# A change to a kernel

A Trainium2 kernel in raw Bass. Each change is traced through the code before it is run; then its result is given, and at the end why.

## The inputs

From the reference program:

~~~python
D_MODEL = 1024
BATCH = 1
SEQ = 256
DEPTH = 4
HEAD_DIM = 64
ROT_DIM = HEAD_DIM // 4
ROPE_THETA = 500000.0
N_MIXERS = 3
A_HEADS = D_MODEL // HEAD_DIM
A_KV_HEADS = 4
A_WINDOW = 128
WIN_BLK = 128
B_HEADS = D_MODEL // HEAD_DIM
B_GROUPS = ((128, 1), (512, 4), (2048, 16))
C_HEADS = D_MODEL // HEAD_DIM
MOBA_BLOCK = 256
MOBA_TOPK = 3
MOBA_QCHUNK = 16
D_FF = ((8 * D_MODEL + 3 * 256 - 1) // (3 * 256)) * 256
DN_ALPHA = (2 * DEPTH) ** 0.25
DN_BETA = (8 * DEPTH) ** -0.25
LN_EPS = 1e-5
NEG = -1e30
DEPTH_2 = 2
MEM_TOKENS = 256
N_BRANCH = 4
BRANCH_DIM = 512
CONV_DIM = 512
CONV_WIDTH = 3
DSA_HEADS = 8
DSA_HEAD_DIM = 64
IDX_HEADS = 8
IDX_DIM = 64
TOPK_MAX = 256
Q_BLOCK = 128
HG_HEADS = 4
HG_DK = 128
HG_DV = 128
HG_CHUNK = 64
MEM_HEADS = 4
MEM_HEAD_DIM = 128
ROT_DIM_2 = DSA_HEAD_DIM // 4
FFN_DIM = ((8 * D_MODEL // 3 + 255) // 256) * 256
EPS = 1e-6
IN_COLS = sum(SPLIT_SIZES)
_drawn_inputs = setup_inputs
def setup_inputs(seed=0):
    out = dict(first_inputs(seed))
    for name, value in second_inputs(seed + 1).items():
        if name != "x":
            out[name + "_2"] = value
    return out
def setup_inputs(seed=0):
    import zlib
    import numpy as np
    out = dict(_drawn_inputs(seed))
    spreads = {}
    factors = {'a_b_qkv': 2.876,
     'a_sinks': 5.562,
     'dsa_q_norm_2': 8.0,
     'dsa_k_norm_2': 8.0,
     'hgrn_lower_bounds_2': 4.111,
     'hgrn_out_norm_2': 5.581,
     'mem_norm_2': 8.0,
     'mem_q_norm_2': 8.0,
     'mem_k_norm_2': 8.0,
     'norm_ffn_2': 2.752}
    for name, (base, spread) in spreads.items():
        noise = np.random.default_rng([zlib.crc32(name.encode()), seed]).standard_normal(out[name].shape)
        drawn = base * np.exp(spread * noise) if base else spread * noise
        out[name] = __import__('jax').numpy.asarray(drawn.astype(out[name].dtype))
    for name, factor in factors.items():
        out[name] = (out[name] * factor).astype(out[name].dtype)
    return out
~~~

## The kernel

This version passes the check below. Parts that the changes do not touch are left out, as marked.

~~~python
from contextlib import ExitStack
import concourse.bass as bass
from concourse import mybir
import numpy as np
F32 = mybir.dt.float32
F32R = mybir.dt.float32r
I32 = mybir.dt.int32
ALU = mybir.AluOpType
ACT = mybir.ActivationFunctionType
AX = mybir.AxisListType
P = 128
SEQ, D = 256, 1024
T = SEQ // P
KC = D // P
NW = 512
FF = 2816
FN = NW // 2
FJ = FF // FN
BY_COLUMNS = range(2, FJ - 1)
SLOTS = 3
HD, ROT = 64, 16
HALF = ROT // 2
THETA = 500000.0
DEPTH, DEPTH2 = 4, 2
# ... lines 25 to 27 left out
BY = -HD ** -0.5
# ... lines 29 to 40 left out
PI_IN = 3.1415925
# ... lines 42 to 46 left out
    def did(self, ins):
        ins.then_inc(self.sem, 1)
        self.n += 1
    def settle(self, but=0):
# ... lines 51 to 53 left out
        self.first, self.rest, self.count = first, rest, count
# ... lines 55 to 57 left out
def build(nc, x_in, positions, ln_g, ln_b, a_w_qkv, a_b_qkv, a_sinks, a_w_o, a_b_o, b_w_qkv, b_w_o, c_w_qkv, c_w_o,
# ... lines 59 to 61 left out
    with ctx:
# ... lines 63 to 68 left out
        raw = sb("raw", [P, SLOTS, KC * NW])
        wlo = nc.alloc_sbuf_tensor_at("wlo", [P, SLOTS, KC * NW], F32R, offset=-(-rope_at // 32) * 32 + 128)
        whi = sb("whi", [P, SLOTS, KC * NW], F32R)
# ... lines 72 to 83 left out
        pts = sb("pts", [P, 2, 768])
# ... lines 85 to 89 left out
        AREA = 9 * 1024
        dn_off = -(-nc.sbuf_base // 32) * 32
        arena = sb("arena", [P, AREA])
# ... lines 93 to 106 left out
        dlo = nc.alloc_sbuf_tensor_at("dlo", [P, 2, 2, D], F32R, offset=dn_off)
        dhi_at = {(0, 0): dn_off + 16 * D, (0, 1): dn_off + 20 * D, (1, 0): dn_off + 24 * D, (1, 1): sm_at + 4 * D}
# ... lines 109 to 122 stand in the diff
        silu_g = tok[:, 1].rearrange("p t c -> p (t c)")[:, 0:T * FN].rearrange("p (t f) -> p t f", t=T)
# ... lines 124 to 130 left out
        HSTATE = [blk(0)[:, 0:512], blk(0)[:, 512:1024], blk(2)[:, 0:512]]
# ... lines 132 to 137 left out
        banks = {n: ctx.enter_context(nc.psum_tensor(f"bank_{n}", [P, 512], F32))
                 for n in ("L0", "L1", "S0", "S1", "T0", "T1", "O0", "O1")}
        LB, SB, TB, OB = (["L0", "L1"], ["S0", "S1"], ["T0", "T1"], ["O0", "O1"])
        QB = SB + LB
        ACC = [["S0", "S1"], ["O0", "O1"]]
        UB = LB + TB
        raw_full = [[sem(f"raw_full{q}_{h}") for h in range(2)] for q in range(SLOTS)]
        hi_done, lo_done = sem("hi_done"), sem("lo_done")
        pool_hi = sem("pool_hi")
        lin_done = sem("lin_done")
        aev, dev = sem("act_evacuated"), sem("dve_evacuated")
        draw_full = [sem("draw_full0"), sem("draw_full1")]
        dhi_done, dlo_done = sem("dhi_done"), sem("dlo_done")
        down_done = sem("down_done")
        sum_done, half_done = sem("sum_done"), sem("half_done")
        gate_summed, silu_done, h_done = sem("gate_summed"), sem("silu_done"), sem("hidden_done")
        tp_done = sem("transposed")
        thi_done, tlo_done = sem("thi_done"), sem("tlo_done")
        turn_done = sem("turn_done")
# ... lines 157 to 160 left out
        pt_done, pt_act_done, rl_done = sem("pt_done"), sem("pt_act_done"), sem("rl_done")
        pv_done, o_done = sem("pv_done"), sem("o_done")
        var_done, rstd_done = sem("var_done"), sem("rstd_done")
        x_ready = sem("x_ready")
        in_full, out_full = [sem("in_full0"), sem("in_full1")], sem("out_full")
        loaded, sinks_full, late_loaded = sem("loaded"), sem("sinks_full"), sem("late_loaded")
        gb_full, rows_full = sem("gb_full"), sem("rows_full")
# ... lines 168 to 176 left out
        chunks = []
        lin_at, fin, early = {}, {}, {}
        hi_by_pool = set()
        n = dict(lin=0, part=0, w=0, d=0, aev=0, dev=0, tp=0, sg=0, turn=0, rope=0, seg=0, unit=0, pv=0, o=0, stat=0, ffn=0, gb=0,
                 xr=0, h=0, ttr=0, p=0, sc=0, sc2=0, pt=0, pta=0, nb=0, rel=0, conv=0, hga=0, hgd=0, hgp=0, sel=0, inn=0, gs=0)
        def add(kind, **kw):
            st = dict(kind=kind, at=dict(n), deferred=False, **kw)
            stages.append(st)
            return st
# ... lines 186 to 188 left out
        def split(src, ready, dst, nkc=KC, inside=False, rest=None):
# ... lines 190 to 200 left out
        def renorm(norm, dst, alpha, lhs=None, weights=None, bias=False, begun=None):
# ... lines 202 to 226 left out
        def linear(lhs, loads, ncols, evac, nkc=KC, turned=False, func=ACT.Copy, narrow=None, after=(),
                   into=LB, mid=None, inside=None, inside_at=3, **kw):
            st = add("linear", lhs=lhs, ncols=ncols, nkc=nkc, turned=turned, evac=evac, w=n["w"], mid=mid, inside=inside,
                     func=func, narrow=narrow, after=after, into=into, inside_at=inside_at, skip=0, c0=0, whole=ncols,
                     within=None, between=None, **kw)
            chunks.append((loads, nkc, ncols))
            for t in range(T):
                finishes(n["w"], t, t == T - 1)
            n["w"] += 1
            if evac in ("act",):
                n["aev"] += 2
            else:
                n["dev"] += 2
            return st
# ... lines 241 to 249 left out
        def column_fills(lhs, loads, dsts, after, into):
            w, cs, both = n["w"], NW // 2, []
# ... lines 252 to 258 stand in the diff
                n["aev"] += 2
# ... lines 260 to 262 left out
        def pair(lhs, loads, evac, kws, apart=False):
# ... lines 264 to 281 left out
        def turn(src, ready, dst, nb_=4, by=1.0):
            st = add("turn", src=src, ready=ready, dst=dst, nb=nb_, by=by)
            n["tp"] += T
            n["turn"] += T
            return st
        def turn_within(late, src, ready, dst, nb_=4, by=1.0):
            st = turn(src, ready, dst, nb_, by)
            st["kind"], late["within"] = "turn_within", st
        def turn_inside(src, ready, dst, by=1.0):
            st = add("turn_inside", src=src, ready=ready, dst=dst, nb=4, by=by)
            n["turn"] += T
            return st
        def part(st, first, last):
            add("part", of=st, first=first, last=last)
            st["skip"] = last
        def rope(buf, nh, table, after, inside=False):
            st = add("rope_inside" if inside else "rope", buf=buf, nh=nh, table=table, after=after)
            n["rope"] += 1
            if inside:
                return st, (rope_done, n["rope"])
            return (rope_done, n["rope"])
        def headnorm(buf, nh, hd, gain, after, gate=None):
# ... lines 304 to 307 left out
        def attention(units, ready, first, behind, lead=2, in_twos=False, fill=(), ps=sm, rounds=(), shared=False, left=0, lows=None, highs=None, turned=None):
# ... lines 309 to 345 left out
            if turned:
                for g in range(4):
                    turned["at_tp"][g] = n["tp"]
                    turned["when"][g] = (o_done, n["o"] + (g + 1) * len(units) // 4)
                    n["tp"] += 1
            n["unit"] += len(units)
# ... lines 352 to 357 stand in the diff
        def across(dst, per, place, at):
# ... lines 359 to 361 left out
        def paired(pairs, first, qb, ps_at, pts_at, to, fill=(), turns=(), ropes=(), splits=(), parts=(), late_low=False):
            at_turns, to["late_low"] = dict(turns), late_low
            st = add("paired", pairs=pairs, first=first, qb=qb, fill=[q for q, _ in fill], turns=at_turns,
                     ropes=dict(ropes), splits=splits, parts=parts, to=to, out=None, rest=None)
# ... lines 366 to 398 left out
            for j in range(len(pairs) + 2):
# ... lines 400 to 403 left out
                if j in at_turns:
                    at_turns[j]["at"]["tp"] = n["tp"]
                    n["tp"] += T
# ... lines 407 to 421 stand in the diff
                u["ends"] = ps
# ... lines 423 to 432 stand in the diff
            second[0], last_ffn[0] = None, st
# ... lines 434 to 478 left out
        x_is = (in_full[1], 16)
        lhs = rows_of(x, [(in_full[t], 16) for t in range(T)])
# ... lines 481 to 483 left out
        for i in range(DEPTH):
            kind, j = i % 3, i // 3
            if kind == 0:
# ... lines 487 to 494 stand in the diff
                    return [(0, cols(a_w_qkv[j], c * NW, (c + 1) * NW))]
                tks = [next_tok(), next_tok()]
# ... lines 497 to 501 left out
# ... lines 502 to 516 stand in the diff
                    for t in range(T):
                        m, nk = causal(1, t)
                        rows.append(([(m, [(head_ap(qT, h, t * P, t * P + P),
                                            kT[HD * (h % 2):HD * (h % 2) + HD, kv, 0:nk], nk)])],
                                     [vv[:, s, kv * HD:kv * HD + HD] for s in range(nk // P)]))
# ... lines 522 to 532 stand in the diff
                kT = [blk(3 + g).rearrange("p (h s) -> p h s", s=SEQ) for g in range(3)]
                vv = [blk(6 + g).rearrange("p (t c) -> p t c", t=T) for g in range(3)]
# ... lines 535 to 540 left out
                for half in range(2):
# ... lines 542 to 555 left out
                    for which, g in todo:
# ... lines 557 to 559 left out
                            add("exp_table")
# ... lines 561 to 567 stand in the diff
                        if which < 2:
                            ok = rope(b_heads(dst), 8, 0, done)
# ... lines 570 to 593 left out
                    if half == 0:
# ... lines 595 to 602 left out
                        paired(pairs, first, to=to[0], fill=[(st, (0, 1, 2)), (early_[0], (2, 4, 6)), (early_[1], (6, 8, 9))],
                               ropes={7: q_rope}, turns={9: q_turn}, late_low=True,
                               splits={0: (w1, (0,)), 1: (w1, (1,)), 3: (w1 + 1, (0,)), 4: (w1 + 1, (1,)), 6: (w1 + 2, (0,)),
                                       8: (w1 + 2, (1,))},
                               **banked)
# ... lines 608 to 618 stand in the diff
                qT = blk(0, 2048).rearrange("p (h s) -> p h s", s=SEQ)
                kT = blk(2, 2048).rearrange("p (h s) -> p h s", s=SEQ)
                vv = blk(4, 2048).rearrange("p (t c) -> p t c", t=T)
# ... lines 622 to 652 left out
                for h0 in range(0, 16, 2):
                    two = []
                    for h in (h0, h0 + 1):
# ... lines 656 to 660 left out
                        two.append(dict(rows=rows, sink=None, needs=qk_ok if h >= 8 else None,
                                        needs_v=v_ok[h // 8] if h % 8 == 0 else None))
                    pairs.append(two)
# ... lines 664 to 674 stand in the diff
                sgs = [q["sg"] + g + 1 for q in to for g in range(len(q["dst"])) for _ in range(KC // (len(to) * len(q["dst"])))]
# ... lines 676 to 678 left out
            x_is = (x_ready, n["xr"])
# ... lines 680 to 685 stand in the diff
                x_is = (x_ready, n["xr"])
# ... lines 687 to 694 left out
        for l in range(DEPTH2):
# ... lines 696 to 785 left out
            for h in range(8):
# ... lines 787 to 791 left out
                                 [dvv[:, s, :] for s in range(t + 1)]))
# ... lines 793 to 799 stand in the diff
            add("conv", l=l, after=conv_in)
# ... lines 801 to 861 left out
        full, count = [], [0] * SLOTS
        for w, (loads, _, _) in enumerate(chunks):
            count[w % SLOTS] += 16 * (2 if loads[0] == "ffn" else len(loads))
            full.append(count[w % SLOTS])
        hi_at, made = {}, [0, 0]
# ... lines 867 to 870 left out
        def wide(buf, w, nkc, ncols):
            return buf[:, w % SLOTS, 0:nkc * ncols].rearrange("p (k n) -> p k n", n=ncols)
# ... lines 873 to 876 left out
        def filled(fill, i, steps, left=0):
            per, total = T * KC, T * KC * len(fill) - left
# ... lines 879 to 884 stand in the diff
            a, m, b = st["span"]
            def upto(q):
                first, second = (min(max((q - u) / (v - u), 0), 1) for u, v in ((a, m), (m, b)))
                return st["skip"] + int((KC - st["skip"]) * first) + int(KC * second)
            return [upto(i), upto(i + 1)]
        def ended(st, i):
            a, b = portion(st, i) if i >= 0 else (0, st["skip"])
            return [t for t in range(T) if a < (t + 1) * KC <= b]
        def freed(w, h):
            if h == 0 and w - SLOTS in early:
                return (part_done, early[w - SLOTS])
            return (lin_done, fin[w - SLOTS])
# ... lines 897 to 977 left out
        def _(pool):
# ... lines 979 to 990 left out
            pool.iota(dist[:, :], pattern=[[-1, SEQ]], base=P, channel_multiplier=1).then_inc(const_done, 1)
# ... lines 992 to 997 stand in the diff
                step.settle()
                pool.tensor_tensor(rs[:, 0:count], vst[:, 0:count], mhalf[:, 0:count], ALU.pow).then_inc(rstd_done, 1)
            for st in stages:
                if st["kind"] == "gains":
                    for s_, v in st["after"]:
                        if v:
                            pool.wait_ge(s_, v)
                    for k, row in enumerate(st["rows"]):
                        pool.dma_start(gb[:, k, :], row.partition_broadcast(P)).then_inc(gb_full, 16)
                elif st["kind"] == "late_loads":
                    for l in range(DEPTH2):
                        for k, (g, o, w) in enumerate(((dsa_q_norm, 0, 64), (dsa_k_norm, 64, 64), (hg_out_norm, 128, 128),
                                                       (mem_q_norm, 256, 128), (mem_k_norm, 384, 128))):
                            pool.dma_start(gains[:, l, o:o + w], g[l].partition_broadcast(P)).then_inc(late_loaded, 16)
# ... lines 1012 to 1016 left out
                elif st["kind"] == "pool_splits":
# ... lines 1018 to 1043 stand in the diff
                        pool.wait_ge(s_, v)
                    pool.dma_start(r[:, :, :], mem[0].rearrange("(t p) d -> p t d", p=P)).then_inc(rows_full, 16)
                    pool.dma_start(mem_gain, mem_norm.partition_broadcast(P)).then_inc(rows_full, 16)
                    pool.dma_start(mix_gain, norm_mix[st["l"]].partition_broadcast(P)).then_inc(rows_full, 16)
# ... lines 1048 to 1072 left out
        def _(act):
# ... lines 1074 to 1096 left out
            def heads_hi(st):
                at = st["at"]
                for t in range(T):
                    act.wait_ge(tp_done, at["tp"] + t + 1)
                    act.activation(st["dst"][:, 0:st["nb"], t * P:t * P + P],
                                   banks[TB[(at["tp"] + t) % 2]][:, 0:st["nb"] * P].rearrange("p (h s) -> p h s", s=P),
                                   ACT.Copy, scale=st["by"]).then_inc(turn_done, 1)
            def group_high(to, first, g):
                act.wait_ge(pv_done, first + (g + 1) * to["per"])
                act.activation(to["dst"][g][0], of_group(to, g), ACT.Copy).then_inc(thi_done, 1)
# ... lines 1107 to 1111 left out
            def evacuated(st, t, bank):
                act.wait_ge(lin_done, lin_at[st.get("key", st["w"]), t])
                ps = banks[bank]
                if st["turned"]:
                    act.activation(st["dst"][:, 2 * t:2 * t + 2, :], ps[:, :].rearrange("p (h s) -> p h s", s=SEQ),
                                   st["func"]).then_inc(aev, 1)
                elif st["narrow"]:
                    kd, dvv = st["narrow"]
                    step.did(act.activation(kd[:, t, 0:HD], ps[:, 0:HD], ACT.Copy))
                    step.did(act.activation(dvv[:, t, :], ps[:, 64:128], ACT.Copy))
                    step.did(act.activation(kd[:, t, 128:128 + HD], ps[:, 128:192], ACT.Copy))
                    act.activation(iwb[:, t, :], ps[:, 192:200], ACT.Copy, scale=8 ** -0.5).then_inc(aev, 1)
                else:
                    act.activation(st["dst"][:, t, :], ps[:, 0:st["ncols"]], st["func"]).then_inc(aev, 1)
# ... lines 1126 to 1129 left out
            for st in stages:
# ... lines 1131 to 1251 left out
                elif st["kind"] == "spread":
                    U, to, lag = st["units"], st["to"], st["lag"]
                    def exps(i):
# ... lines 1255 to 1259 left out
                        ins.then_inc(p_done, 1)
                    def scales(i):
# ... lines 1262 to 1264 left out
                        act.activation(smflat[:, q], smflat[:, q], ACT.Copy, scale=rl[:, k % 4, 0:1]).then_inc(scaled, 1)
                    for late in st["fill"]:
                        after(late)
                    for i in range(st["steps"]):
                        if i < len(U):
# ... lines 1270 to 1283 stand in the diff
                        u, k = U[i], at["unit"] + i
# ... lines 1285 to 1442 left out
                        act.activation(tiled(4)[:, t, :], banks[TB[(at["tp"] + t) % 2]][:, :], ACT.Copy) \
# ... lines 1444 to 1453 left out
        def _(dve):
            step = Steps(dve, dve_step)
            splitting = [0]
            def split_lo(w, halves=(0, 1)):
                splitting[0] = 2 * w + halves[-1] + 1
                if w >= WIDE:
                    return
                _, nkc, ncols = chunks[w]
                for h in halves:
                    ks = slice(h * nkc // 2, (h + 1) * nkc // 2)
                    dve.wait_ge(*hi_at[w, h])
                    dve.tensor_tensor(wide(wlo, w, nkc, ncols)[:, ks, :], wide(raw, w, nkc, ncols)[:, ks, :],
                                      wide(whi, w, nkc, ncols)[:, ks, :].bitcast(F32), ALU.subtract).then_inc(lo_done, 1)
# ... lines 1467 to 1476 left out
            def group_low(to, g):
                hi, lo = to["dst"][g]
                dve.wait_ge(thi_done, to["sg"] + g + 1)
                dve.tensor_tensor(lo, of_group(to, g), hi.bitcast(F32), ALU.subtract).then_inc(tlo_done, 1)
# ... lines 1481 to 1508 left out
                    dve.tensor_tensor_reduce(out=smflat[:, 0:D], in0=st["dst"][:, t, :], in1=st["dst"][:, t, :], scale=1.0,
                                             scalar=0.0, op0=ALU.mult, op1=ALU.add,
                                             accum_out=vst[:, t:t + 1]).then_inc(var_done, 1)
# ... lines 1512 to 1515 left out
                    step.did(dve.scalar_tensor_tensor(out=x[:, t, :], in0=st["dst"][:, t, :], scalar=mv[:, t, 0:1],
                                                      in1=gb[:, 0, :], op0=ALU.subtract, op1=ALU.mult))
# ... lines 1518 to 1526 left out
                    dve.scalar_tensor_tensor(out=r[:, t, :], in0=st["dst"][:, t, :], scalar=rs[:, t:t + 1],
                                             in1=gb[:, 0, :], op0=ALU.mult, op1=ALU.mult).then_inc(x_ready, 1)
# ... lines 1529 to 1536 left out
            def rms_rows(st, src, gain):
                dve.wait_ge(rstd_done, st["at"]["stat"] + 1)
                for t in range(T):
                    dve.scalar_tensor_tensor(out=r[:, t, :], in0=src[:, t, :], scalar=rs[:, t:t + 1], in1=gain,
                                             op0=ALU.mult, op1=ALU.mult).then_inc(x_ready, 1)
            def biased(st, t, bank):
                dve.wait_ge(rows_full, 16 * st["inn"])
# ... lines 1544 to 1550 stand in the diff
                    step.did(dve.tensor_tensor(kd[:, :, e, :], ps[:, 0:256].rearrange("p (h d) -> p h d", d=HD),
                                               abias[:, c0:c0 + 256].rearrange("p (h d) -> p h d", d=HD), ALU.add))
                dve.tensor_tensor(st["v"][:, t, :], ps[:, 256:512], abias[:, c0 + 256:c0 + 512], ALU.add).then_inc(dev, 1)
            def rotated(st):
                at = st["at"]
                dve.wait_ge(*st["after"])
                if at["rope"]:
                    dve.wait_ge(rope_done, at["rope"])
                nh, rtmp = st["nh"], (rtmp1, rtmp2)[st["table"]]
                x1, x2 = st["buf"][:, :, :, 0:HALF], st["buf"][:, :, :, HALF:ROT]
                cs, sn = (f[:, st["table"]].unsqueeze(2).to_broadcast([P, T, nh, HALF]) for f in (rope_c, rope_s))
                tm = [rtmp[:, q, 0:T * nh * HALF].rearrange("p (t h c) -> p t h c", t=T, h=nh) for q in range(4)]
                for q, (a, b) in enumerate(((x1, cs), (x2, sn), (x2, cs), (x1, sn))):
                    step.did(dve.tensor_tensor(tm[q], a, b, ALU.mult))
                step.settle()
                step.did(dve.tensor_tensor(x1, tm[0], tm[1], ALU.subtract))
                dve.tensor_tensor(x2, tm[2], tm[3], ALU.add).then_inc(rope_done, 1)
# ... lines 1568 to 1587 left out
            for st in stages:
# ... lines 1589 to 1734 left out
                elif st["kind"] == "split" and not st["deferred"]:
                    for g in range(st["nkc"] // 2):
# ... lines 1737 to 1742 stand in the diff
                    dve.wait_ge(rope_done, at["rope"])
                    dve.tensor_copy(st["buf"][:, :, :, HD:2 * HD], st["buf"][:, :, :, 0:HD]).then_inc(rope_done, 1)
                elif st["kind"] == "headnorm":
                    nh, hd = st["nh"], st["hd"]
                    dve.wait_ge(*st["after"])
                    dve.wait_ge(x_ready, at["xr"])
                    if at["rope"]:
                        dve.wait_ge(rope_done, at["rope"])
# ... lines 1751 to 1797 left out
                elif st["kind"] == "spread":
# ... lines 1799 to 1801 left out
                    def maxima(i):
# ... lines 1803 to 1807 left out
                            step.did(dve.tensor_copy(smflat[:, u["ends"]:u["ends"] + 3 * P + 2:3 * P + 1],
                                                     least.to_broadcast([P, 2])))
                        dve.wait_ge(s_done, at["seg"] + i + 1)
                        name = st["qb"][i % len(st["qb"])]
                        for row, (c0, c1) in enumerate(((0, P), (P, 3 * P))):
                            dve.tensor_tensor_reduce(out=smflat[:, u["ps"] + c0:u["ps"] + c1], in0=banks[name][:, c0:c1],
                                                     in1=u["rows"][row][0][0][0], scale=1.0, scalar=least, op0=ALU.add,
                                                     op1=ALU.min, accum_out=nb[:, k % 4, row:row + 1]).then_inc(ttr_done, 1)
# ... lines 1816 to 1823 stand in the diff
                        dve.reciprocal(rl[:, k % 4, :], ls[:, k % 4, :]).then_inc(rl_done, 1)
                    for i in range(st["steps"]):
                        if i < len(U):
# ... lines 1827 to 1839 stand in the diff
                        u, k = U[i], at["unit"] + i
# ... lines 1841 to 1851 left out
                            dve.tensor_tensor_reduce(out=shape(st["ps"][:, k % 3, off:off + width]),
                                                     in0=shape(banks[st["qb"][(u["bank0"] + bank) % len(st["qb"])]][:, b0:b0 + width]), in1=m,
                                                     scale=1.0, scalar=least, op0=ALU.add, op1=ALU.min,
                                                     accum_out=acc).then_inc(ttr_done, 1)
# ... lines 1856 to 1894 left out
                                step.did(dve.tensor_copy(smflat[:, u["ps"]:u["ps"] + 3 * P + 2:3 * P + 1],
                                                         least.to_broadcast([P, 2])))
# ... lines 1897 to 1903 left out
                                dve.tensor_tensor_reduce(out=shape(smflat[:, u["ps"] + off:u["ps"] + off + width]),
                                                         in0=shape(banks[name][:, b0:b0 + width]), in1=m, scale=1.0, scalar=least,
                                                         op0=ALU.add, op1=ALU.min, accum_out=acc).then_inc(ttr_done, 1)
# ... lines 1907 to 1917 left out
                                dve.tensor_copy(pflat[:, u["pts"] + c0 - u["edge"]:u["pts"] + c1 - u["edge"]],
                                                banks[TB[(u["tp0"] + q) % 2]][:, 0:c1 - c0]).then_inc(pt_done, 1)
# ... lines 1920 to 1980 left out
                        dve.tensor_tensor(yt_lo[dst], turned_rows(at["tp"] + hidden_turn(j, t), t), yt_hi[dst].bitcast(F32),
                                          ALU.subtract).then_inc(tlo_done, 1)
# ... lines 1983 to 2132 left out
                    dve.tensor_copy(HSTATE[0], banks["O0"][:, :]).then_inc(hg_dve, 1)
# ... lines 2134 to 2183 left out
        def _(pe):
# ... lines 2185 to 2199 left out
            def turn_heads(st):
                at = st["at"]
                pe.wait_ge(*st["ready"])
                for t in range(T):
                    name = TB[(at["tp"] + t) % 2]
                    take(name)
                    for b in range(st["nb"]):
                        mm = pe.transpose(banks[name][:, b * P:(b + 1) * P], st["src"][:, t, b * P:(b + 1) * P], ident[:, :])
                    mm.then_inc(tp_done, 1)
                    held[name] = (turn_done, at["turn"] + t + 1)
# ... lines 2210 to 2288 left out
            ALL, LATE = list(range(KC)), 6
            for st in stages:
# ... lines 2291 to 2443 left out
                elif st["kind"] == "spread":
                    U, to, lag = st["units"], st["to"], st["lag"]
                    pe.wait_ge(*st["first"])
                    def scores_of_two(i):
# ... lines 2448 to 2450 left out
                        for row, c0 in enumerate((0, P)):
                            for w, name in enumerate(names):
                                qq, kk, nk = U[i + w]["rows"][row][0][0][1][0]
                                mm = pe.matmul(banks[name][:, c0:c0 + nk], qq, kk, start=True, stop=True)
                                if row:
# ... lines 2456 to 2462 stand in the diff
                        for c in range(0, 3 * P, P):
                            mm = pe.transpose(banks[name][:, c:c + P], smflat[:, u["ps"] + c:u["ps"] + c + P], ident[:, :])
                        mm.then_inc(tp_done, 1)
                        held[name] = (pt_done, at["pt"] + i + 1)
                    def values_of_two(i):
                        g, q = divmod(i // 2, 2)
                        name = OB[g % 2]
                        if q == 0:
                            take(name)
                        pe.wait_ge(pt_done, at["pt"] + i + 2)
                        for s, (c0, c1) in enumerate(((0, 2 * P), (2 * P, 3 * P))):
                            for w in range(2):
                                u = U[i + w]
                                mm = pe.matmul(banks[name][w * HD:(w + 1) * HD, q * SEQ + s * P:(q + 1) * SEQ], u["rows"][1][1][s],
                                               pflat[:, u["pts"] + c0:u["pts"] + c1], start=(s == 0), stop=(s == 1))
                        mm.then_inc(pv_done, 1)
# ... lines 2479 to 2499 stand in the diff
                    def scores(i):
# ... lines 2501 to 2770 left out
~~~

## The check

Each version is built for the chip and then run in the instruction-level simulator with its race detector on. The run must end, and the outputs must be finite and agree with the reference within bounds. A version can fail by a data race, a semaphore race, a deadlock, NaN or inf, wrong values, a read of memory that it has not written, or a refusal by the build. The simulator fills memory that was never written with NaN and refuses most reads of bytes that still belong to an earlier tile.

## Change 1, to the kernel above

~~~diff
--- before.py
+++ after.py
@@ -109,14 +109,13 @@
         dhi = {q: nc.alloc_sbuf_tensor_at(f"dhi{q[0]}{q[1]}", [P, D], F32R, offset=at) for q, at in dhi_at.items()}
         hg_values = nc.alloc_sbuf_tensor_at("hg_values", [P, T, NW], F32, offset=yt_lo_at)
         gb = arena[:, 7 * 1024:9 * 1024].rearrange("p (a n) -> p a n", a=2)
-        abias = arena[:, 3584:3584 + 1536]
-        abo = arena[:, 5120:6144]
         def blk(i, n=1024):
             return arena[:, i * 1024:i * 1024 + n]
         pflat = pts[:, :, :].rearrange("p a b -> p (a b)")
         sqr, rtmp2 = pflat[:, 0:1024], pflat[:, 1024:1536].rearrange("p (k c) -> p k c", k=4)
         rtmp1 = r[:, 0, 0:512].rearrange("p (k c) -> p k c", k=4)
         smflat = sm[:, :, :].rearrange("p a b -> p (a b)")
+        abias, abo, bias_q = pflat, smflat[:, 0:D], r[:, 1, 0:NW]
         mem_gain, mix_gain = smflat[:, 0:D], pflat[:, 0:D]
         hyc = smflat[:, 0:1024].rearrange("p (t c) -> p t c", t=T)
         hid = tok[:, 0].rearrange("p t c -> p (t c)").rearrange("p (b t f) -> p b t f", b=2, t=T)
@@ -252,7 +251,7 @@
             chunks.append((loads, KC, NW))
             for half, dst in enumerate(dsts):
                 both.append(add("fill", lhs=lhs, ncols=cs, nkc=KC, turned=False, evac="act", w=w, key=(w, half), mid=None,
-                                inside=None, into=into, func=ACT.Copy, narrow=None, after=after, skip=0, c0=half * cs,
+                                inside=None, into=into[half], func=ACT.Copy, narrow=None, after=after, skip=0, c0=half * cs,
                                 whole=NW, within=None, dst=dst))
                 for t in range(T):
                     finishes((w, half), t, False)
@@ -352,6 +351,9 @@
             n["pv"] += len(units)
             n["o"] += len(units)
             return (o_done, n["o"])
+        def biases(j, after):
+            add("abias", j=j, after=after)
+            n["inn"] += 3
         def pool_splits(ws, after=None):
             hi_by_pool.update(ws)
             add("pool_splits", ws=ws, after=after)
@@ -407,15 +409,19 @@
             n["unit"] += len(pairs)
             n["pv"] += len(pairs)
             return st
-        def spread(units, ready, first, behind, to, lag, ring, stride, lead=2, fill=(), lows=None, highs=None, parts=None,
-                   rest=None):
-            made = \
-                add("spread", parts=parts or {}, rest=rest, out=None, units=units, ready=ready, first=first, behind=behind, to=to, lag=lag, lead=lead, fill=fill,
-                qb=SB if fill else QB, lows=lows or {}, highs=highs or {}, steps=len(units) + lag + 1)
-            for st in behind:
-                st["deferred"] = True
-            for st in fill:
-                st["kind"] = "fill"
+        def spread(units, ready, first, to, lag, ring, stride, lead=2, fill=(), late=False, needs=None, ropes=None, turns=None,
+                   pool_highs=None, lows=None, highs=None, parts=None, rest=None):
+            values = {}
+            for j in range(len(units) // 2):
+                at = 2 * j + lag + 2
+                values[at + 1 if late and at < len(units) else at] = j
+            last_of = sorted(values)[1::2]
+            st = add("spread", units=units, ready=ready, first=first, to=to, lag=lag, lead=lead, fill=fill, qb=SB if fill else QB,
+                     values=values, late=late, needs=needs or {}, ropes=ropes or {}, turns=turns or {}, pool_highs=pool_highs or {},
+                     lows=lows or {}, highs=highs or {}, parts=parts or {}, rest=rest, out=None, steps=max(values) + 1,
+                     ends={at: g for g, at in enumerate(last_of)})
+            for q in fill:
+                q["kind"] = "fill"
             for i, u in enumerate(units):
                 edge, ps = 1 if u["sink"] else 0, stride * (i % ring)
                 u["ps"], u["pts"] = ps + edge, 3 * P * (i % 4)
@@ -423,10 +429,17 @@
                 u["exp"] = [slice(ps, ps + edge + P), slice(ps + edge + P, ps + 3 * P + 2 * edge)]
             n["seg"] += len(units)
             n["ttr"] += T * len(units)
-            for q in ("p", "sc", "sc2", "tp", "pt", "unit"):
+            for i in range(len(units) + lag):
+                if i >= lag:
+                    units[i - lag]["tp"] = n["tp"]
+                    n["tp"] += 1
+                if i in st["turns"]:
+                    st["turns"][i]["at"]["tp"] = n["tp"]
+                    n["tp"] += T
+            for q in ("p", "sc", "sc2", "pt", "unit"):
                 n[q] += len(units)
             n["pv"] += len(units) // 2
-            return made
+            return st
         def ffn(lhs, w_up, w_dn, alpha, evacuate=False, mem=None):
             st = add("ffn", lhs=lhs, second=second[0], w=n["w"], d=n["d"], wu=w_up, wd=w_dn, alpha=alpha,
                      evacuate=evacuate, index=n["ffn"], mem=mem, then=None, mem_split=None)
@@ -487,8 +500,8 @@
                 qT = blk(0, 2048).rearrange("p (h s) -> p h s", s=SEQ)
                 kT = blk(2, 1024).rearrange("p (h s) -> p h s", s=SEQ)
                 vv = blk(3, 512).rearrange("p (t c) -> p t c", t=T)
-                add("abias", j=j, after=[x_is if i == 0 else (down_done, n["d"])])
-                n["inn"] += 2
+                if i == 0:
+                    biases(j, [x_is])
                 def heads(tk):
                     return tk.rearrange("p t (h d) -> p t h d", d=HD)
                 def a_cols(c):
@@ -502,15 +515,22 @@
                 k_ok = rope(heads(tks[0]), 8, 0, is_in[0])
                 pair_end()
                 q_ok = rope(heads(tks[1]), 8, 0, is_in[1])
-                turn(tks[0], k_ok, kT)
+                v_ok = (dev, n["dev"])
                 add("exp_table")
                 add("biased_rows", inn=n["inn"])
                 tk = next_tok()
-                linear(lhs, a_cols(1), NW, "bias", tk=tk, c=1, v=vv, inn=n["inn"])
-                ok = rope(heads(tk), 8, 0, (dev, n["dev"]))
+                late = linear(lhs, a_cols(1), NW, "bias", tk=tk, c=1, v=vv, inn=n["inn"])
+                late["kind"], late["span"], w1 = "fill", (-1, 0, 6), late["w"] + 1
+                ok = (dev, n["dev"])
+                part(late, 0, 5)
+                turn(tks[0], k_ok, kT)
                 turn(tks[1], q_ok, qT[:, 0:4], by=BY)
+                add("high_ahead", w=w1)
+                add("low_ahead", w=w1, half=0)
                 first = (turn_done, n["turn"])
-                behind = [turn(tk, ok, qT[:, 4:8], by=BY)]
+                part(late, 5, 8)
+                rope_in, ok = rope(heads(tk), 8, 0, ok, inside=True)
+                turn_in = turn_inside(tk, ok, qT[:, 4:8], by=BY)
                 units = []
                 for h in range(16):
                     kv, rows = h // 4, []
@@ -522,11 +542,13 @@
                     units.append(dict(rows=rows, dv=HD, sink=(j, h)))
                 to = [across([[q[:, 2 * g:2 * g + 2, :] for q in (xt_hi, xt_lo)] for g in range(4)], 2, lambda q: q * SEQ,
                              lambda g: OB[g % 2])]
-                pool_splits([n["w"] + 1])
-                att = spread(units, [(turn_done, n["turn"]), (dev, n["dev"])], first, behind, to[0], 3, 5, 400,
-                             lows={18: (n["w"] + 1, (0,))}, parts={16: [(0, 0, 0, 2)], 17: [(0, 0, 2, 4)], 18: [(1, 0, 0, 4)]},
-                             rest=[(0, 0, 4, 6), (0, 1, 0, 6), (0, 0, 6, 8), (0, 1, 6, 8), (1, 0, 4, 8), (1, 1, 0, 4), (1, 1, 4, 6),
-                                   None, (1, 1, 6, 8)])
+                hi_by_pool.add(w1 + 1)
+                att = spread(units, [v_ok], first, to[0], 3, 5, 400, fill=[late], late=True, needs={8: (turn_done, n["turn"])},
+                             ropes={6: rope_in}, turns={7: turn_in}, pool_highs={2: (w1 + 1, 0), 5: (w1 + 1, 1)},
+                             lows={3: (w1, (1,)), 10: (w1 + 1, (0,)), 18: (w1 + 1, (1,))},
+                             parts={10: [(0, 0, 0, 2)], 14: [(0, 0, 2, 4)], 16: [(1, 0, 0, 4)], 18: [(0, 0, 4, 6)]},
+                             rest=[(0, 1, 0, 4), (0, 0, 6, 8), (0, 1, 4, 8), (1, 0, 4, 8), (1, 1, 0, 4), (1, 1, 4, 6), None,
+                                   (1, 1, 6, 8)])
                 wo, bias = a_w_o[j], True
             elif kind == 1:
                 qT = [blk(g).rearrange("p (h s) -> p h s", s=SEQ) for g in range(3)]
@@ -561,7 +583,7 @@
                         if (which, g, half) == (2, 2, 1):
                             v_ok = [(aev, n["aev"] + 2), (aev, n["aev"] + 4)]
                             sts = column_fills(lhs, b_cols(which, g, half), [dst[:, :, 0:256], dst[:, :, 256:512]], after,
-                                               ["L0", "L0"])
+                                               [["L0", "O0"], ["L0", "L0"]])
                             continue
                         st = linear(lhs, b_cols(which, g, half), NW, "act", dst=dst, after=after)
                         done = (aev, n["aev"])
@@ -608,11 +630,11 @@
                     else:
                         w1 = n["w"]
                         pool_splits([w1, w1 + 1, w1 + 2])
-                        att = paired(pairs, first, to=to[1], fill=[(sts[0], (0, 1, 2)), (sts[1], (2, 3, 5))],
-                                     splits={0: (w1, (0,)), 1: (w1, (1,)), 4: (w1 + 1, (0,)), 6: (w1 + 1, (1,)),
-                                             9: (w1 + 2, (0, 1))},
-                                     parts={6: [(0, 0, 0, 2)], 7: [(0, 0, 2, 4)],
-                                            8: [(0, 0, 4, 6), (0, 1, 0, 4), (1, 0, 0, 2)], 9: [(0, 1, 4, 6), (1, 0, 2, 4)]}, **banked)
+                        att = paired(pairs, first, to=to[1], fill=[(sts[0], (0, 0.5, 1)), (sts[1], (1, 3, 5))],
+                                     splits={0: (w1, (0,)), 1: (w1, (1,)), 3: (w1 + 1, (0,)), 8: (w1 + 1, (1,)),
+                                             9: (w1 + 2, (0,))},
+                                     parts={5: [(0, 0, 0, 2)], 6: [(0, 0, 2, 4)], 7: [(0, 0, 4, 6)],
+                                            8: [(0, 1, 0, 4), (1, 0, 0, 2)], 9: [(0, 1, 4, 6), (1, 0, 2, 4)]}, **banked)
                 att["rest"] = [(1, 1, 0, 4), (0, 0, 6, 8), (0, 1, 6, 8), (1, 0, 4, 8), (1, 1, 4, 6), None, (1, 1, 6, 8)]
                 wo, bias = b_w_o[j], False
             else:
@@ -664,11 +686,11 @@
                 w1 = late[0]["w"]
                 pool_splits([w1 + 1, w1 + 2, w1 + 3, w1 + 4, w1 + 5])
                 att = paired(pairs, first, SB, lambda q, w: (2 * (q % 2) + w) * 384, lambda q, w: w * 384, both,
-                             fill=[(late[0], (0, 0.5, 1)), (late[1], (1, 2, 3)), (late[2], (3, 4, 6))], ropes=ropes_, turns=turns_,
+                             fill=[(late[0], (0, 0.5, 1)), (late[1], (1, 2, 3)), (late[2], (3, 4, 5))], ropes=ropes_, turns=turns_,
                              splits={0: (w1 + 1, (0, 1)), 2: (w1 + 2, (0, 1)), 4: (w1 + 3, (0, 1)), 6: (w1 + 4, (0,)),
                                      7: (w1 + 4, (1,)), 8: (w1 + 5, (0,)), 9: (w1 + 5, (1,))},
-                             parts={6: [(0, 0, 0, 2)], 7: [(0, 0, 2, 4)], 8: [(0, 1, 0, 4), (1, 0, 0, 2)],
-                                    9: [(1, 0, 2, 4), (0, 0, 4, 6), (0, 1, 4, 6)]})
+                             parts={5: [(0, 0, 0, 2)], 6: [(0, 0, 2, 4)], 7: [(0, 1, 0, 2)],
+                                    8: [(0, 1, 2, 4), (1, 0, 0, 2), (0, 0, 4, 6)], 9: [(1, 0, 2, 4), (0, 1, 4, 6)]})
                 att["rest"] = [(1, 1, 0, 4), (0, 0, 6, 8), (0, 1, 6, 8), (1, 0, 4, 8), (1, 1, 4, 6), None, (1, 1, 6, 8)]
                 wo, bias = c_w_o[j], False
             if att:
@@ -680,6 +702,8 @@
             load_gains([ln_g[i, 1], ln_b[i, 1]], [x_is])
             if i == 0:
                 add("late_loads")
+            if i + 1 < DEPTH and (i + 1) % 3 == 0:
+                biases((i + 1) // 3, [(pv_done, n["pv"])])
             if i < DEPTH - 1:
                 ffn(lhs, w_gate_up[i], w_down[i], ALPHA)
                 lhs = renorm("layer", r, ALPHA)
@@ -793,7 +817,7 @@
                 units.append(dict(rows=rows, dv=HD, sink=None))
             to = across([[q[:, 2 * g:2 * g + 2, :] for q in (yt_hi, yt_lo)] for g in range(2)], 2, lambda q: q * SEQ,
                         lambda g: OB[g % 2])
-            spread(units, [(aev, small_ok[1])], (turn_done, n["turn"]), [], to, 2, 4, 384, fill=fill,
+            spread(units, [(aev, small_ok[1])], (turn_done, n["turn"]), to, 2, 4, 384, fill=fill,
                    highs={4: (a_w + 1, (0,)), 6: (a_w + 1, (1,))},
                    lows={3: (a_w, (1,)), 5: (a_w + 1, (0,)), 7: (a_w + 1, (1,))})
             ylhs = (tlo_done, [[to["sg"] + k // 2 + 1 for k in range(4)]] * T, (yt_hi, yt_lo))
@@ -879,6 +903,14 @@
             a, b = total * i // steps, total * (i + 1) // steps
             return [(st, max(a - q * per, 0), min(b - q * per, per)) for q, st in enumerate(fill)
                     if a < (q + 1) * per and b > q * per]
+        def inside_step(fill, i, steps):
+            if fill and "span" in fill[0]:
+                return [(st, *portion(st, i)) for st in fill]
+            return filled(fill, i, steps)
+        def inside_ends(fill, i, steps):
+            if fill and "span" in fill[0]:
+                return [(st, t) for st in fill for t in ended(st, i)]
+            return ends(fill, i, steps)
         def ends(fill, i, steps, left=0):
             return [(st, t) for st, a, b in filled(fill, i, steps, left) for t in range(T) if a < (t + 1) * KC <= b]
         def portion(st, i):
@@ -992,6 +1024,17 @@
             for i in range(HALF):
                 pool.memset(freq[:, i:i + 1], float(np.float32(THETA) ** np.float32(-2.0 * i / ROT))) \
                     .then_inc(const_done, 1)
+            def high(w, h, e):
+                _, nkc, ncols = chunks[w]
+                if e == 0:
+                    pool.wait_ge(*freed(w, h))
+                    pool.wait_ge(raw_full[w % SLOTS][h], full[w])
+                ks = slice((2 * h + e) * nkc // 4, (2 * h + e + 1) * nkc // 4)
+                ins = pool.tensor_copy(wide(whi, w, nkc, ncols)[:, ks, :], wide(raw, w, nkc, ncols)[:, ks, :])
+                if e == 0:
+                    step.did(ins)
+                else:
+                    ins.then_inc(pool_hi, 1)
             def rstd(st, count, scale, eps):
                 pool.wait_ge(var_done, st["at"]["stat"] + 1)
                 step.did(pool.tensor_scalar(vst[:, 0:count], vst[:, 0:count], scale, eps, ALU.mult, ALU.add))
@@ -1018,26 +1061,23 @@
                     if st["after"]:
                         pool.wait_ge(*st["after"])
                     for w in st["ws"]:
-                        _, nkc, ncols = chunks[w]
                         for h in range(2):
-                            pool.wait_ge(*freed(w, h))
-                            pool.wait_ge(raw_full[w % SLOTS][h], full[w])
                             for e in range(2):
-                                ks = slice((2 * h + e) * nkc // 4, (2 * h + e + 1) * nkc // 4)
-                                ins = pool.tensor_copy(wide(whi, w, nkc, ncols)[:, ks, :], wide(raw, w, nkc, ncols)[:, ks, :])
-                                if e == 0:
-                                    step.did(ins)
-                            ins.then_inc(pool_hi, 1)
+                                high(w, h, e)
                 elif st["kind"] == "spread":
                     for i, u in enumerate(st["units"]):
                         k = st["at"]["unit"] + i
                         pool.wait_ge(rl_done, k + 1)
                         q = slice(u["ps"] + P, u["ps"] + 3 * P)
                         pool.tensor_scalar(smflat[:, q], smflat[:, q], rl[:, k % 4, 1:2], None, ALU.mult).then_inc(scaled_2, 1)
+                        for e in range(2):
+                            if i - e in st["pool_highs"]:
+                                high(*st["pool_highs"][i - e], e)
                 elif st["kind"] == "abias":
                     for s_, v in st["after"]:
                         pool.wait_ge(s_, v)
                     pool.dma_start(abias, a_b_qkv[st["j"]].partition_broadcast(P)).then_inc(rows_full, 16)
+                    pool.dma_start(bias_q, a_b_qkv[st["j"], NW:2 * NW].partition_broadcast(P)).then_inc(rows_full, 16)
                     pool.dma_start(abo, a_b_o[st["j"]].partition_broadcast(P)).then_inc(rows_full, 16)
                 elif st["kind"] == "load_mem":
                     for s_, v in st["after"]:
@@ -1270,14 +1310,18 @@
                             exps(i)
                         if 1 <= i <= len(U):
                             scales(i - 1)
-                        if i > lag and (i - lag) % 4 == 0:
-                            group_high(to, at["pv"], (i - lag) // 4 - 1)
+                        if i in st["ends"]:
+                            group_high(to, at["pv"], st["ends"][i])
+                        if i in st["turns"]:
+                            heads_hi(st["turns"][i])
                         if i in st["highs"]:
                             split_hi(*st["highs"][i])
-                        for late, t in ends(st["fill"], i - 1, st["steps"]):
+                        for late, t in inside_ends(st["fill"], i - 1, st["steps"]):
+                            if late["evac"] == "act":
+                                evacuated(late, t, LB[t])
+                    for late, t in inside_ends(st["fill"], st["steps"] - 1, st["steps"]):
+                        if late["evac"] == "act":
                             evacuated(late, t, LB[t])
-                    for late, t in ends(st["fill"], st["steps"] - 1, st["steps"]):
-                        evacuated(late, t, LB[t])
                 elif st["kind"] == "attention":
                     U = st["units"]
                     def exps(i):
@@ -1544,7 +1588,8 @@
                 dve.wait_ge(lin_done, lin_at[st["w"], t])
                 ps, c0 = banks[bank], st["c"] * NW
                 if st["c"] < 2:
-                    dve.tensor_tensor(st["tk"][:, t, :], ps[:, :], abias[:, c0:c0 + NW], ALU.add).then_inc(dev, 1)
+                    row = (abias[:, 0:NW], bias_q)[st["c"]]
+                    dve.tensor_tensor(st["tk"][:, t, :], ps[:, :], row, ALU.add).then_inc(dev, 1)
                     return
                 kd = st["tk"][:, t, :].rearrange("p (h e d) -> p h e d", e=2, d=HD)
                 for e in range(2):
@@ -1737,6 +1782,8 @@
                         group_lo(st, g)
                 elif st["kind"] == "rope":
                     rotated(st)
+                elif st["kind"] == "low_ahead":
+                    split_lo(st["w"], (st["half"],))
                 elif st["kind"] == "last_low":
                     group_low(st["to"], len(st["to"]["dst"]) - 1)
                 elif st["kind"] == "dup":
@@ -1816,8 +1863,8 @@
                     def copies(i):
                         u = U[i]
                         dve.wait_ge(pv_done, at["pv"] + max(i // 2 - 1, 0))
-                        dve.wait_ge(tp_done, at["tp"] + i + 1)
-                        dve.tensor_copy(pflat[:, u["pts"]:u["pts"] + 3 * P], banks[TB[(at["tp"] + i) % 2]][:, 0:3 * P])                            .then_inc(pt_done, 1)
+                        dve.wait_ge(tp_done, u["tp"] + 1)
+                        dve.tensor_copy(pflat[:, u["pts"]:u["pts"] + 3 * P], banks[TB[u["tp"] % 2]][:, 0:3 * P]).then_inc(pt_done, 1)
                     def reciprocal(i):
                         k = at["unit"] + i
                         dve.wait_ge(p_done, at["p"] + i + 1)
@@ -1827,13 +1874,18 @@
                             maxima(i)
                         if 1 <= i <= len(U):
                             reciprocal(i - 1)
-                        if i > lag + 1 and (i - lag - 1) % 4 == 0:
-                            group_low(to, (i - lag - 1) // 4 - 1)
+                        if i - 1 in st["ends"]:
+                            group_low(to, st["ends"][i - 1])
                         if 0 <= i - lag < len(U):
                             copies(i - lag)
+                        for late, t in inside_ends(st["fill"], i - 1, st["steps"]):
+                            if late["evac"] == "bias":
+                                biased(late, t, LB[t])
+                        if i in st["ropes"]:
+                            rotated(st["ropes"][i])
                         if i in st["lows"]:
                             split_lo(*st["lows"][i])
-                    group_low(to, len(U) // 4 - 1)
+                    group_low(to, len(to["dst"]) - 1)
                 elif st["kind"] == "attention":
                     U = st["units"]
                     def maxima(i):
@@ -2456,7 +2508,7 @@
                                     mm.then_inc(s_done, 1)
                                     held[name] = (ttr_done, at["ttr"] + T * (i + w + 1))
                     def turned(i):
-                        u, name = U[i], TB[(at["tp"] + i) % 2]
+                        u, name = U[i], TB[U[i]["tp"] % 2]
                         pe.wait_ge(scaled, at["sc"] + i + 1)
                         pe.wait_ge(scaled_2, at["sc2"] + i + 1)
                         take(name)
@@ -2479,21 +2531,27 @@
                         if q:
                             held[name] = (tlo_done, to["sg"] + g + 1)
                     for i in range(st["steps"]):
+                        ahead = st["late"] and i <= len(U)
                         if i == st["lead"]:
-                            for late in st["behind"]:
-                                turn_heads(late)
                             for s_, v in st["ready"]:
                                 pe.wait_ge(s_, v)
+                        if i in st["needs"]:
+                            pe.wait_ge(*st["needs"][i])
                         if i < len(U) and i % 2 == 0:
                             scores_of_two(i)
+                        if i in st["values"] and ahead:
+                            values_of_two(2 * st["values"][i])
                         if 0 <= i - lag < len(U):
                             turned(i - lag)
-                        if i > lag and (i - lag) % 2 == 0:
-                            values_of_two(i - lag - 2)
+                        if i in st["turns"]:
+                            turn_heads(st["turns"][i])
+                        if i in st["values"] and not ahead:
+                            values_of_two(2 * st["values"][i])
+                        for late, a, b in inside_step(st["fill"], i, st["steps"]):
+                            if a < b:
+                                product(late, a, b)
                         for piece in st["parts"].get(i, ()):
                             output(st["out"], *piece)
-                        for late, a, b in filled(st["fill"], i, st["steps"]):
-                            product(late, a, b)
                 elif st["kind"] == "attention":
                     U = st["units"]
                     pe.wait_ge(*st["first"])
~~~

### Trace

1. The hunks, in order.
   - Aliases: `abias` becomes `pflat`, `abo` becomes `smflat[:, 0:D]`, and `bias_q` becomes `r[:, 1, 0:NW]`. All three left the arena.
   - `column_fills`: `into[half]` gives each half its own bank list.
   - `biases(j, after)`: an `abias` stage that adds 3 to `n["inn"]`.
   - `spread`: maps `values` and `ends`, per-unit `tp`, and ropes, turns and pool highs.
   - Layer kind 0: the c=1 linear becomes a fill, with rope and turn moved inside.
   - Kinds 1 and 2: fill spans and parts are moved, and in kind 1 the splits too.
   - After `load_gains` of the ffn: `biases((i + 1) // 3, [(pv_done, n["pv"])])`.
   - DSA call: `[]` is dropped.
   - Helpers `inside_step` and `inside_ends`, and Pool `high`, with a third bias DMA into `bias_q`.
   - ACT, DVE and PE loops follow the maps. `biased` reads `bias_q` for c=1. `low_ahead` is added.

2. `spread` maps, 16 units, lag 3, late. For j=0..5, `at` is 5,7,...,15, all below 16, so the keys are 6,8,10,12,14,16. For j=6,7 the keys are 17 and 19. `last_of` is [8,12,16,19], `steps` is 20, and `ends` is {8:0, 12:1, 16:2, 19:3}. DVE does `group_low` at 9, 13 and 17, and the last one after the loop, so there are four of four.

3. Can `copies` and `values_of_two` block each other? `copies(4)` at step 7 waits for `pv_done` 1, given by the values at PE step 6, which need copies 0 and 1 from steps 3 and 4. `copies(6)` at step 9 waits for 2, given at step 8. `copies(14)` at step 17 waits for 6, given at step 16, where `ahead` is still true because 16 <= 16. The last pair at 19 needs `copies(15)` from step 18. This closes at `values[at + 1 if late and at < len(units) else at] = j`.

4. DSA call, 8 units, lag 2: keys 4,6,8,10, ends 6 and 10, steps 11. The old conditions gave value steps 4,6,8,10, high steps 6 and 10, and steps 8+2+1 = 11. It is unchanged.

5. Transposition numbers. The builder gives unit i-3 its `tp` at i, then adds 2 for the turn at 7. PE runs `turned(i - lag)` and then `turn_heads`, the same order, and DVE reads `TB[u["tp"] % 2]`. The two sides agree. A turn takes both TB banks and leaves the parity as it was.

6. The late c=1 linear. `part(late, 0, 5)` and `part(late, 5, 8)` leave `skip` at 8. With span (-1,0,6), `upto(q)` is 8+int(8q/6): 8 at q=0, 12 at 3, 16 at 6. DVE at i=0 gets `ended(-1)`, t=0, and at i=6 gets `ended(5)`, t=1. `rotated` follows at 6, PE turns at 7 and ACT `heads_hi` at 7. PE waits for the turn at step 8 through `needs`, and heads 8 and up first use `qT[:, 4:8]` there. No cycle shows.
   The scores run on SB (`fill` is non-empty) and the fill on LB, so the banks are disjoint.

7. Bias bytes in layer 0. `pts` holds 2*768 = 1536 elements, which is exactly the qkv row. `abias` is read by c=2 and c=0 before `copies` overwrites `pflat`. `abo` is read in `biased_rows`, ahead of `maxima` in the DVE order. c=1 is evacuated at spread steps 0 and 6, by which time `pflat` is being overwritten, and so it reads `bias_q`. Rope temporaries use `r[:, 0, 0:512]`, not row 1. Each reader waits for `rows_full, 16 * st["inn"]`, and three DMAs match `n["inn"] += 3`. Layer 0 closes.

8. Bias bytes for layer 3. At i=2, (i+1)%3 is 0, so the `abias` stage stands after `load_gains` and before `ffn(lhs, w_gate_up[i], ...)`. Pool waits for `x_ready` in the gains stage, then for `pv_done`, then issues `pool.dma_start(bias_q, ...)` into `r[:, 1, 0:512]`. Past uses of `r` by the attention renorm are behind that `x_ready`. What of the next use?
   The next stages are the ffn and `lhs = renorm("layer", r, ALPHA)`. The DVE layer norm reads `in0=st["dst"][:, t, :]` with dst = `r`, over all 1024 columns (`in1=gb[:, 0, :]`). For it to be the residual plus the ffn output, `r[:, 1, :]` must be written with that sum after the feed-forward product. The lines that write it are left out, but the printed operand requires the write.

9. Is that write ordered with the DMA into `bias_q`? The only completion signal of the DMA is `rows_full`. The printed DVE waits on it are in `biased`, reached in layer 3 after the renorm. The `gb_full` wait before the norm covers gain DMAs issued earlier by Pool. The Trainium skill's DMA page says that only the full completion count shows that a DMA's data has landed, so earlier issue on the same queue orders nothing here. The DMA write and the DVE sum write of `r[:, 1, 0:512]` are unordered, and so is the norm's read.

10. Could the timing hide it? If the DMA lands first, the sum overwrites the bias, and layer 3's c=1 evacuation adds residual values in place of `a_b_qkv[1, 512:1024]`. If it lands later, the norm's input is damaged. Either order gives wrong values, and the detector meets the unordered pair before the outputs are compared. The old stage waited for `down_done` and wrote into the arena, so it had no such overlap with `r`.

11. Do the other two rows share the fault? The down weights occupy the arena up to byte 28*D, and their last high piece lies at `sm_at + 4 * D`, which is element 1024 of `smflat`. `abo` covers 0:1024, so it ends just before. The layer norm uses `mv`. The printed square sum that writes `smflat[:, 0:D]` stands beside the rms form, and which norms reach it is in left-out lines. `pflat` has no printed writer between.

12. Remaining hunks. `high` waits for `freed` and `raw_full` at e=0 and raises `pool_hi` at e=1, one increment per half as before. `pool_highs` at 2 and 5 put pieces at steps 2,3 and 5,6, and the low halves at 10 and 18 follow. `["L0","O0"]` for the first column fill depends on `paired` lines left out, as do the moved `parts`. These stay undecided.

13. Weighing. The new spread schedule is consistent. The fault certain from the printed lines is `bias_q` in `r[:, 1, 0:NW]`, loaded before the layer-2 ffn while the following renorm uses `r` as its sum buffer. No wait orders the two, so the forecast is a data race, with wrong values behind it.

Verdict before the run: it fails with a data race (chance of passing: 12 in 100).

### Result

The version failed with a data race.

~~~text
RaceCondition: Single-core race (core 0)
WRITE(r) without proper synchronization with prior op WRITE(r) that updates rows_full to 80, but this WRITE only waited on rows_full >= 48. The prior op is SDMA packets on SWDGE queue 0 (qPoolDynamic) engines 0,1,2,3,4,5,6,7,8,9,10,11,12,13,14,15 (#34 on engine 0).
Prior Instruction I-1212 :  PL DMACopy out=[dt.float32@r_set+1024:[[2048, 128], [1, 512]]] in=[dt.float32@in_a_b_qkv_set+2048:[[0, 128], [1, 512]]] queue=qPoolDynamic mode=Copy oob_is_err=True cce_op=AluOpType.bypass single_packet=False ant_dge_precooked=False  update:S[rows_full]+=16
Current Instruction I-6123 : DVE TensorScalarPtr wait:S[down_done]>=33 out=[dt.float32@r_set+1024:[[2048, 128], [1, 512]]] in=[dt.float32@x_set+1024:[[2048, 128], [1, 512]], 1.681792830507429, dt.float32@bank_O0_set:[[512, 128], [1, 512]]] op0=AluOpType.mult reverse0=False op1=AluOpType.add reverse1=False apply_transpose=False is_tensor_scalar_addr=False is_scalar_tensor_tensor=True is_tensor_tensor_scan=False negate_second_output=False  update:S[dve_evacuated]++1
~~~

## Trying a fix

Steps 8 and 9 found it. The message's I-1212 is the `bias_q` load, taking `rows_full` from 64 to 80; I-6123 is the layer-2 sum into `r`, with DVE having waited only for 48. That load alone must follow the layer-2 renorm's `x_ready`.

~~~diff
--- before.py
+++ after.py
@@ -352,7 +352,7 @@
             n["o"] += len(units)
             return (o_done, n["o"])
-        def biases(j, after):
-            add("abias", j=j, after=after)
-            n["inn"] += 3
+        def biases(j, after, which):
+            add("abias", j=j, after=after, which=which)
+            n["inn"] += len(which)
         def pool_splits(ws, after=None):
             hi_by_pool.update(ws)
@@ -501,6 +501,5 @@
                 kT = blk(2, 1024).rearrange("p (h s) -> p h s", s=SEQ)
                 vv = blk(3, 512).rearrange("p (t c) -> p t c", t=T)
-                if i == 0:
-                    biases(j, [x_is])
+                biases(j, [x_is], (0, 1, 2) if i == 0 else (1,))
                 def heads(tk):
                     return tk.rearrange("p t (h d) -> p t h d", d=HD)
@@ -704,5 +703,5 @@
                 add("late_loads")
             if i + 1 < DEPTH and (i + 1) % 3 == 0:
-                biases((i + 1) // 3, [(pv_done, n["pv"])])
+                biases((i + 1) // 3, [(pv_done, n["pv"])], (0, 2))
             if i < DEPTH - 1:
                 ffn(lhs, w_gate_up[i], w_down[i], ALPHA)
@@ -1077,7 +1076,7 @@
                     for s_, v in st["after"]:
                         pool.wait_ge(s_, v)
-                    pool.dma_start(abias, a_b_qkv[st["j"]].partition_broadcast(P)).then_inc(rows_full, 16)
-                    pool.dma_start(bias_q, a_b_qkv[st["j"], NW:2 * NW].partition_broadcast(P)).then_inc(rows_full, 16)
-                    pool.dma_start(abo, a_b_o[st["j"]].partition_broadcast(P)).then_inc(rows_full, 16)
+                    places = ((abias, a_b_qkv[st["j"]]), (bias_q, a_b_qkv[st["j"], NW:2 * NW]), (abo, a_b_o[st["j"]]))
+                    for q in st["which"]:
+                        pool.dma_start(places[q][0], places[q][1].partition_broadcast(P)).then_inc(rows_full, 16)
                 elif st["kind"] == "load_mem":
                     for s_, v in st["after"]:
~~~

At layer 3 `x_is` is the layer-2 renorm's `x_ready`, so the sum and the norm's reads of `r` precede the load. The counts stay 48 and 96, and every bias reader of layer 3 waits for all three rows. Pool waits only on work that DVE reaches before `biased`, so no cycle appears. The early `abias` and `abo` rows remain exposed to left-out writers of `pflat` and `smflat` during the feed-forward block, which is the main risk. Chance of passing: 77 in 100.

The patched version passed the check.

The pass confirms that issuing the `bias_q` load after layer 2's renorm orders it against the sum; it was not run on a chip. It cures the fault and gives up only the overlap of that load with the layer-2 feed-forward block. "every bias reader of layer 3 waits for all three rows" is printed in full for c=1 only. For `biased_rows` the printed line passes the count, but its wait is left out, and for c=2 and c=0 the count that is passed is left out. No run tested the early `abias` and `abo` loads alone.

## Why change 1 failed

The rule is the one on the Trainium skill's DMA page: a DMA's data has landed only at its full completion count. A DVE write into the same bytes must be ordered with the DMA: a wait for that count does it, or issuing the DMA after the writer is done. Before the change the bias rows lay in the arena, and those of layer 3 were loaded after `down_done`.

A chip can be harmed: a load landing before the sum loses its bias to the sum, and one landing between the sum and the norm's last read damages the norm's input (not run).

The trace in hindsight. The forecast was right, and steps 8 and 9 decided it. The message confirms the writer that step 8 had to infer from left-out lines. Step 1 says that all three names left the arena, but `bias_q` is a new view that was never there. Two later steps overstate. Step 7 says that `pflat` is being overwritten when c=1 is evacuated at spread steps 0 and 6, but `copies` starts at step 3 with lag 3, so this holds for step 6 only. Step 10's "Either order gives wrong values" leaves out a load that lands after the norm's last read, which would do no harm. The patched version keeps the early loads of `abias` and `abo`, the moved parts and `["L0","O0"]`, so the doubts left open in steps 11 and 12 are settled for the simulator only. Step 13 called the fault certain, though its clashing writer was unprinted and inferred.

To carry over. When a load is moved ahead of a stage, or its destination becomes an alias of a working buffer, list every read and write of those bytes by other work that is not ordered before the load's issue, up to the last read of the loaded row. Each must be ordered with the load: a wait on the load's own semaphore before it does that, or issuing the load after it. A wait before a write removes the race but not the loss of the loaded row, so a write that comes before the reader calls for the later issue.
